# A change to a kernel

A Trainium2 kernel in raw Bass. Each change is traced through the code before it is run; then its result is given, and at the end why.

## The inputs

From the reference program:

~~~python
D_MODEL = 2048
BATCH = 1
SEQ = 512
DEPTH = 1
HEAD_DIM = 64
ATTN_GROUPS = ((128, 1), (512, 4), (2048, 16))
N_ATTN_GROUPS = len(ATTN_GROUPS)
ATTN_HEADS_PER_GROUP = 8
ATTN_HEADS = N_ATTN_GROUPS * ATTN_HEADS_PER_GROUP
ATTN_WIDTH = ATTN_HEADS * HEAD_DIM
ATTN_OUT_WIDTH = ATTN_HEADS_PER_GROUP * HEAD_DIM
ALIBI_MAX_BIAS = 8.0
RWKV_HEADS = 16
RWKV_WIDTH = RWKV_HEADS * HEAD_DIM
DECAY_LORA = 64
ICLR_LORA = 64
GATE_LORA = 160
N_DIRS = 2
N_BRANCHES = 2
RWKV_IN_WIDTH = 3 * RWKV_WIDTH + DECAY_LORA + ICLR_LORA + GATE_LORA
IN_WIDTH = 3 * ATTN_WIDTH + RWKV_IN_WIDTH + N_BRANCHES * D_MODEL
FFN_HIDDEN = -(-8 * D_MODEL // (3 * 256)) * 256
RMS_EPS = 1e-6
GN_EPS = 64e-5
L2_EPS = 1e-12
NEG_INF = -1e30
kernel_name = 'hybrid_dilated_attn_rwkv7_swiglu'
_drawn_inputs = setup_inputs
def setup_inputs(seed: int = 0) -> dict:
    key = jax.random.key(seed)
    ks = jax.random.split(key, 26)
    f32 = jnp.float32
    def nrm(k, shape, scale):
        return jax.random.normal(k, shape, f32) * scale
    L, C = DEPTH, RWKV_WIDTH
    ramp = jnp.linspace(-6.0, -1.0, C, dtype=f32)
    return {
        'x': nrm(ks[0], (BATCH, SEQ, D_MODEL), 1.0),
        'norm1_w': 1.0 + nrm(ks[1], (L, D_MODEL), 0.05),
        'w_in': nrm(ks[2], (L, D_MODEL, IN_WIDTH), D_MODEL ** -0.5),
        'b_gate': nrm(ks[3], (L, N_BRANCHES, D_MODEL), 0.1),
        'q_norm_w': 1.0 + nrm(ks[4], (L, HEAD_DIM), 0.05),
        'k_norm_w': 1.0 + nrm(ks[5], (L, HEAD_DIM), 0.05),
        'shift_mu_prev': jax.random.uniform(ks[6], (L, RWKV_IN_WIDTH), f32, 0.0, 0.5),
        'shift_mu_next': jax.random.uniform(ks[7], (L, RWKV_IN_WIDTH), f32, 0.0, 0.5),
        'decay_w0': ramp + nrm(ks[8], (L, N_DIRS, C), 0.1),
        'decay_w2': nrm(ks[9], (L, N_DIRS, DECAY_LORA, C), 0.5 * DECAY_LORA ** -0.5),
        'iclr_a0': nrm(ks[10], (L, N_DIRS, C), 0.1),
        'iclr_a2': nrm(ks[11], (L, N_DIRS, ICLR_LORA, C), 0.5 * ICLR_LORA ** -0.5),
        'gate_g2': nrm(ks[12], (L, GATE_LORA, C), GATE_LORA ** -0.5),
        'k_k': 0.85 + nrm(ks[13], (L, C), 0.05),
        'k_a': 1.0 + nrm(ks[14], (L, C), 0.05),
        'r_k': nrm(ks[15], (L, RWKV_HEADS, HEAD_DIM), 0.1),
        'ln_x_w': 1.0 + nrm(ks[16], (L, C), 0.05),
        'ln_x_b': nrm(ks[17], (L, C), 0.02),
        'w_branch_attn': nrm(ks[18], (L, ATTN_OUT_WIDTH, D_MODEL), ATTN_OUT_WIDTH ** -0.5),
        'w_branch_rwkv': nrm(ks[19], (L, C, D_MODEL), C ** -0.5),
        'w_out': nrm(ks[20], (L, D_MODEL, D_MODEL), D_MODEL ** -0.5),
        'norm2_w': 1.0 + nrm(ks[21], (L, D_MODEL), 0.05),
        'w_ffn_gate': nrm(ks[22], (L, D_MODEL, FFN_HIDDEN), D_MODEL ** -0.5),
        'w_ffn_up': nrm(ks[23], (L, D_MODEL, FFN_HIDDEN), D_MODEL ** -0.5),
        'w_ffn_down': nrm(ks[24], (L, FFN_HIDDEN, D_MODEL), FFN_HIDDEN ** -0.5),
    }
def setup_inputs(seed=0):
    import zlib
    import numpy as np
    out = dict(_drawn_inputs(seed))
    spreads = {}
    factors = {'b_gate': 4.112,
     'q_norm_w': 8.0,
     'k_norm_w': 8.0,
     'decay_w2': 4.689,
     'iclr_a0': 4.052,
     'k_k': 4.098,
     'k_a': 2.991,
     'ln_x_w': 3.573,
     'ln_x_b': 8.0}
    for name, (base, spread) in spreads.items():
        noise = np.random.default_rng([zlib.crc32(name.encode()), seed]).standard_normal(out[name].shape)
        drawn = base * np.exp(spread * noise) if base else spread * noise
        out[name] = __import__('jax').numpy.asarray(drawn.astype(out[name].dtype))
    for name, factor in factors.items():
        out[name] = (out[name] * factor).astype(out[name].dtype)
    return out
~~~

## The kernel

This version passes the check below. Parts that the changes do not touch are left out, as marked.

~~~python
from contextlib import ExitStack
import numpy as np
import concourse.bass as bass
from concourse import mybir
F32 = mybir.dt.float32
F32R = mybir.dt.float32r
ALU = mybir.AluOpType
ACT = mybir.ActivationFunctionType
AX = mybir.AxisListType
P = 128
SEQ, D_MODEL = 512, 2048
TT = SEQ // P
KD = D_MODEL // P
# ... lines 14 to 22 left out
FFN = 5632
KF = FFN // P
# ... lines 25 to 38 left out
CH = 64
NCH = SEQ // CH
NQ = 4
HALF = 32
PARAMS = {}
# ... lines 44 to 51 left out
N_PARAM_A = PARAMS["w0"][0]
# ... lines 53 to 56 left out
def two_faced(nc, ctx, name, shape):
    with nc.sbuf_tensor(name + "_rounded", shape, F32R) as rounded:
        pass
    return rounded, ctx.enter_context(nc.sbuf_tensor(name + "_plain", shape, F32))
# ... lines 61 to 70 left out
class Step:
    def __init__(self, c, it=0, per=0, outer=0, outer_per=0, loads=0):
        self.c, self.it, self.per, self.outer, self.outer_per = c, it, per, outer, outer_per
        self.slot, self.loads = c % 2, loads
    def count(self, back=0):
# ... lines 76 to 79 left out
def load_slab(sp, g, n, parts):
    if n.c >= 2:
        sp.wait_ge(g.w_lo_ready, n.count(2))
    at = 0
# ... lines 84 to 98 left out
def products(pe, g, n, ks, bank, hi, lo, start=True, stop=True):
# ... lines 100 to 106 left out
def param(g, name, i=0, n=1):
    at = PARAMS[name][0] + i
    return g.params[:, at:at + n]
def scan_masks(pool, g, made_masks):
    c = [0]
    def count(ins):
# ... lines 113 to 118 left out
    count(pool.affine_select(out=sv, in_=sv, compare_op=ALU.not_equal, fill=0.0, base=0,
                             pattern=[[0, NQ], [1, CH]], channel_multiplier=0))
    count(pool.tensor_tensor(g.eyes[:, :], g.ident[:, 0:CH], g.ident[:, CH:2 * CH], ALU.add))
    for j, op in enumerate((ALU.is_gt, ALU.is_ge)):
        count(pool.affine_select(out=g.order[:, j, :], in_=g.order[:, j, :], compare_op=op, fill=0.0, base=CH,
                                 pattern=[[1, CH]], channel_multiplier=-1))
    pool.wait_ge(made_masks, c[0])
    for j, op in enumerate((ALU.is_gt, ALU.is_ge)):
        count(pool.affine_select(out=g.order[0:CH, j, :], in_=g.order[0:CH, j, :], compare_op=op, fill=0.0, base=0,
                                 pattern=[[1, CH]], channel_multiplier=-1))
# ... lines 129 to 167 left out
KH = KD // 2
# ... lines 169 to 214 left out
        for name, which in stages:
# ... lines 216 to 221 left out
def phase_scan(nc, g, a, zt, yt, nb, yb):
    w_in = a["w_in"].rearrange("l (k p) n -> (l p) k n", p=P)
    with ExitStack() as ctx:
        sb = lambda n, s, d=F32: ctx.enter_context(nc.sbuf_tensor(n, s, d))
        sem = nc.alloc_semaphore
# ... lines 227 to 229 left out
        with ExitStack() as early:
            early.enter_context(nc.sbuf_tensor("before_y", [P, 9 * CH], F32))
            y_early = g.y_early = early.enter_context(nc.sbuf_tensor("y_early", [P, 2 * NQ, SEQ], F32))
# ... lines 233 to 246 left out
        low = [sb(f"low{s}", [P, NQ, P]) for s in S2]
# ... lines 248 to 265 left out
        def place(n):
# ... lines 267 to 286 left out
        with nc.Block() as block:
            @block.gpsimd
            def _(pool):
# ... lines 290 to 312 left out
            def _(sp):
                def load(n):
                    s, h, at = place(n)
# ... lines 316 to 333 left out
                for slot in SLOTS:
# ... lines 335 to 337 left out
                    if 0 <= v < NUNIT:
# ... lines 339 to 341 left out
                        if s == 1:
# ... lines 343 to 345 left out
                            for z in S2:
                                src = nb[it % 4, z].rearrange("q (e i) t -> (q e) i t", e=2)
                                for hb in range(2):
                                    at = 8 * (2 * hb + z)
# ... lines 350 to 360 left out
                    if slot % 2 and 0 <= slot + 1 < NUNIT:
# ... lines 362 to 365 left out
                        for s in S2:
# ... lines 367 to 371 left out
                            for hb in range(2):
                                src = yb[it % 2, 8 * (2 * hb + s):8 * (2 * hb + s) + 8, :].rearrange("(q e) (i t) -> e i q t", e=2, t=HALF)
                                for e in range(2):
                                    at = CH * e + HALF * hb
                                    sp.dma_start(d_bd[s][at:at + HALF, :, at:at + HALF], src[e]).then_inc(d_landed[s], 16)
                            for e in range(2):
                                at = CH * e
# ... lines 379 to 386 left out
                    if 0 <= u < NUNIT:
                        s, h, at = place(u)
# ... lines 389 to 404 left out
            def _(act):
# ... lines 406 to 411 left out
                def high(h):
                    if h >= PRE_RAW:
                        act.wait_ge(w_landed[place_of(h, RING)], 16 * ((h - PRE_RAW) // RING + 1))
                    if h >= RING - 1:
                        act.wait_ge(w_used, h - RING + 2)
                    act.copy(hi_half(h), raw_half(w_raw, h)).then_inc(hi_ready, 1)
# ... lines 418 to 489 left out
            def _(dve):
# ... lines 491 to 603 left out
            def _(pe):
# ... lines 605 to 706 left out
                for slot in SLOTS:
                    at, b = tiles_before(slot), bonus_in(slot)
                    c, left = slab_end(slot)
                    for name, which in PE_SLOT:
# ... lines 711 to 716 left out
                        if name in GATE_SHARE:
                            for at in range(at, tiles_after(slot, name)):
                                gate_tile(at, bonuses)
                            at = tiles_after(slot, name)
# ... lines 721 to 734 left out
ATT_PER_PAIR = 6
# ... lines 736 to 742 left out
NLOUT = 4
# ... lines 744 to 759 left out
    p, which = divmod(x - Q0, 3)
# ... lines 761 to 849 left out
def phase_project(nc, g, a, zt, oat):
    w_in = a["w_in"].rearrange("l (k p) n -> (l p) k n", p=P)
    NP = ATTN_HPG // 2
    H = ATTN_HPG
    NH = 2 * N_SLOT
    with ExitStack() as ctx:
        sb = lambda n, s, d=F32: ctx.enter_context(nc.sbuf_tensor(n, s, d))
        ps = lambda n, s: ctx.enter_context(nc.psum_tensor(n, s, F32))
        sem = nc.alloc_semaphore
# ... lines 859 to 914 left out
        def rows(name, src, n):
            at = PARAMS[name][0]
            t, at = (rows_a, at) if at < N_PARAM_A else (rows_b, at - N_PARAM_A)
# ... lines 918 to 921 left out
        for nm, key in (("mu_prev", "shift_mu_prev"), ("mu_next", "shift_mu_next")):
            rows(nm, a[key][:, 0:26 * P].rearrange("l (k p) -> (l k) p", p=P), 26)
            at = PARAMS[nm][0] + 26
            row_loads.append((rows_a[at:at + 1, 0:32], a[key][:, 26 * P:26 * P + 32]))
        for nm, key in (("qn", "q_norm_w"), ("kn", "k_norm_w")):
            at = PARAMS[nm][0]
# ... lines 928 to 947 left out
        with nc.Block() as block:
            @block.sync
            def _(sp):
                def weights(h):
# ... lines 952 to 955 left out
                    col, k = slab_rows(h // 2)[0], (h % 2) * KH
# ... lines 957 to 973 left out
                for t in range(TT):
                    sp.dma_start(x_tok[:, t, :], a["x"][0, t * P:(t + 1) * P, :]).then_inc(x_landed[t], 16)
                    if t == 0:
                        sp.wait_ge(zeroed, 2)
                        dst, src = row_loads[0]
# ... lines 979 to 983 left out
                for s in range(N_SLOT + 2):
# ... lines 985 to 998 left out
                    j, at = divmod(s - A0, ATT_PER_PAIR)
# ... lines 1000 to 1046 left out
            def _(pool):
# ... lines 1048 to 1070 left out
            def _(act):
                def high(h):
                    if h < NH + PRE_HI:
                        act.wait_ge(w_landed[h % RING], 16 * (h // RING + 1))
                        if h >= RING - 1:
                            act.wait_ge(w_used, h - RING + 2)
                        act.copy(hi_half(h), raw_half(w_raw, h)).then_inc(hi_ready, 1)
# ... lines 1078 to 1097 left out
                for s in range(N_SLOT):
                    for name, n in pro_act(s):
# ... lines 1100 to 1107 left out
                        elif name == "take_v0":
                            act.wait_ge(made, PE_DONE["turn_v0", n])
                            act.copy(v_tok[0][:, :, :], pt_ps[:, 0:7, :]).then_inc(taken_act, 1)
                        elif name == "take_v12":
                            act.wait_ge(made, PE_DONE["turn_v12", n])
                            act.copy(v_tok[1][:, :, :], pt_ps[:, 0:4, :])
                            act.copy(v_tok[2][:, :, :], pt_ps[:, 4:8, :]).then_inc(taken_act, 1)
# ... lines 1115 to 1119 left out
                        elif name == "take_p":
                            act.wait_ge(made, PE_DONE["turn_p", n])
                            nb = 8 if att_unit(n)[1] == 0 else 4
                            act.copy(p_t[:, 0:nb, :], pt_ps[:, 0:nb, :]).then_inc(taken_act, 1)
# ... lines 1124 to 1167 left out
                        elif name == "job":
                            kind, z, p = LORA_JOBS[n]
                            src, dst = two_banks(sc_ps)[n % 2], lout[:, n % NLOUT, :]
# ... lines 1171 to 1173 left out
                            if kind == "g":
                                act.copy(dst, src).then_inc(taken_act, 1)
                            else:
                                act.activation(dst, src, ACT.Sigmoid, bias=param(g, "w0" if kind == "w" else "a0", z * 8 + p)).then_inc(taken_act, 1)
# ... lines 1178 to 1181 left out
            def _(dve):
# ... lines 1183 to 1196 left out
                def scale(t):
                    at = 0 if t < TT - 1 else D_MODEL // 2
                    dve.wait_ge(rstd_ready, t + 1)
                    dve.tensor_scalar(x_tok[:, t, at:D_MODEL], x_tok[:, t, at:D_MODEL], rstd[:, t:t + 1], None, ALU.mult).then_inc(scaled_dve, 1)
                def low_h(k):
                    dve.wait_ge(high_ready, k + 1)
                    dve.scalar_tensor_tensor(out=g.h_lo[:, k, :], in0=turn_banks[k % 2][:, :], scalar=param(g, "norm1", k),
                                             in1=g.h_hi[:, k, :].bitcast(F32), op0=ALU.mult, op1=ALU.subtract).then_inc(low_ready, 1)
# ... lines 1205 to 1226 left out
                for s in range(N_SLOT + 1):
                    for name, n in pro_dve(s):
                        if name in ("shift", "take"):
                            dve.wait_ge(w_used, 2 * n + 2)
                            src, rows = bank[n % 2], P
# ... lines 1232 to 1240 left out
                            if name == "take":
                                dve.tensor_copy(o[:, :], src[:, :]).then_inc(taken_dve, 1)
# ... lines 1243 to 1324 left out
                        elif name == "less_top":
# ... lines 1326 to 1329 left out
                            dve.tensor_tensor(m_row[n], m_row[n], m_top, ALU.subtract).then_inc(taken_dve, 1)
# ... lines 1331 to 1352 left out
            def _(pe):
# ... lines 1354 to 1396 left out
                for s in range(1, N_SLOT):
                    k = 0
                    for name, n, tiles in pro_pe(s):
# ... lines 1400 to 1406 left out
                        elif name == "job":
                            kind, z, p = LORA_JOBS[n]
                            o, c = two_banks(sc_ps)[n % 2], slice(p * P, (p + 1) * P)
                            pe.wait_ge(taken_dve, DVE_DONE["low", 4 if kind == "g" else 2])
# ... lines 1411 to 1488 left out
BT = 4
NBLK = KF // BT
NPART = KF
RSLOT = 4
MULTS = ("a12b21", "a11b11", "s1t1", "s2t2", "s3t3", "s4b22", "a22t4")
SUMS = ("t1", "t2", "t3", "t4")
FIRST_PART = 4
CHAIN_BEFORE = {"a12b21": None, "a11b11": None, "s1t1": "a12b21", "s2t2": "a11b11", "s3t3": "s2t2", "s4b22": "s1t1", "a22t4": "s3t3"}
FRESH = ("a12b21", "a11b11", "s1t1")
IN_Y = ("a12b21", "s1t1", "s4b22")
LEFT_OF = {"a11b11": 0, "a22t4": 1, "a12b21": 2, "s1t1": 3, "s2t2": 4, "s3t3": 5, "s4b22": 6}
GOES_TO = {"a12b21": (0, 0), "a11b11": (0, 0), "s1t1": (1, 1), "s2t2": (0, 1), "s3t3": (1, 1), "s4b22": (0, 1), "a22t4": (1, 0)}
def part_of(q):
    return q // 2, MULTS[:FIRST_PART] if q % 2 == 0 else MULTS[FIRST_PART:]
def parts_before(t):
    q = max(t - BT, 0)
    return len(MULTS) * (q // 2) + FIRST_PART * (q % 2)
def slab_unit(t, u):
    return 4 * t + parts_before(t) + u
def mult_unit(n, x):
    j = MULTS.index(x)
    q = 2 * n + (j >= FIRST_PART)
# ... lines 1511 to 1523 stand in the diff
    w_b = a["w_branch_rwkv"].rearrange("l (k p) n -> (l p) k n", p=P)
    w_o = a["w_out"].rearrange("l (k p) n -> (l p) k n", p=P)
    w_g = a["w_ffn_gate"].rearrange("l (k p) n -> (l p) k n", p=P)
    w_u = a["w_ffn_up"].rearrange("l (k p) n -> (l p) k n", p=P)
    w_d = a["w_ffn_down"].rearrange("l (k p) n -> (l p) k n", p=P)
    KA, KB = ATTN_HPG * HEAD_DIM // P, RW // P
    SB, SO = KD, 2 * KD
    HT = SEQ // 2
    NCHUNK = 2 * NBLK
    with ExitStack() as ctx:
        sem = nc.alloc_semaphore
        bank = [ctx.enter_context(nc.psum_tensor(f"f_bank{i}", [P, SEQ], F32)) for i in range(8)]
        hid, plain = two_faced(nc, ctx, "hid", [P, 22, SEQ])
        def lefts(v):
            return v.rearrange("p a n -> p (a n)").rearrange("p (q i n) -> p q i n", q=2, i=len(MULTS))
        hid_plain, sum_plain = plain[:, 14:18, :], plain[:, 18:20, :].rearrange("p a n -> p (a n)")
# ... lines 1540 to 1543 left out
        NP = NPAIR
        sums, y_back, bonus, gate = (g.act_plain[:, k * NP:(k + 1) * NP, :] for k in range(4))
        def wkv(p, n=1):
            t, at = (g.y_early, p) if p < NQ else (sums, p - NQ)
            return t[:, at:at + n, :] if n > 1 else t[:, at, :]
        def backward(p):
            return g.y_early[:, NQ + p, :] if p < NQ else y_back[:, p, :]
        gate_b = g.act_plain[:, KD:2 * KD, :]
# ... lines 1552 to 1564 left out
        act_hi, act_lo = g.act_hi, g.act_lo
        (merged_ready, mhi_ready, mlo_ready, part_ready, gated, mix_used, x2_ready, sq_ready, made_x2, s_ready, root, chain,
         h2hi_ready, h2lo_ready, diag_ready, spread, scaled, upped, sig_ready, gs_ready, hid_ready, turned) = (sem("f_" + n) for n in (
             "merged_ready", "mhi_ready", "mlo_ready", "part_ready", "gated", "mix_used", "x2_ready", "sq_ready", "made_x2",
             "s_ready", "root", "chain", "h2hi_ready", "h2lo_ready", "diag_ready", "spread", "scaled", "upped", "sig_ready", "gs_ready", "hid_ready",
             "turned"))
        slab_landed = [sem(f"f_slab_landed{i}") for i in range(2)]
        right_landed = {x: sem("f_landed_" + x) for x in ("w21", "w11", "w12", "w22")}
# ... lines 1573 to 1579 stand in the diff
        xin_landed = [sem(f"f_xin_landed{i}") for i in range(NX)]
        out_stored = sem("f_out_stored")
        (w_ready, mean_made, d_ready, gsq_ready, var_made, gs_done, groot, gchain, gy_ready, bc_made, gn_chain, go_ready, ohi_ready,
# ... lines 1583 to 1591 left out
            return Step(SO + q, loads=FEWER)
        def unit_of(v, i):
            return v[i // 2][:, KH * (i % 2):KH * (i % 2) + KH, :]
# ... lines 1595 to 1600 stand in the diff
        def high(r):
            return unit_of(g.w_hi, r % RSLOT)
        def low(r):
            return unit_of(g.w_lo, r % RSLOT)
        def wait_slot(e, r):
            if r >= RSLOT:
# ... lines 1607 to 1613 stand in the diff
            return v[:, p, i:i + n, :].rearrange("p i n -> p (i n)")
        def by_tokens(c, t):
            return x2[:, 4 * c:4 * c + 4, t * P:(t + 1) * P]
# ... lines 1617 to 1628 left out
        with nc.Block() as block:
            @block.sync
            def _(sp):
# ... lines 1632 to 1678 left out
                for q in range(KD):
                    n = outp(q)
                    c, i = divmod(q, 4)
                    sp.wait_ge(g.w_lo_ready, n.count(2))
# ... lines 1683 to 1690 left out
                def slab_load(t, u):
# ... lines 1692 to 1694 left out
                    else:
                        sp.wait_ge(g.w_lo_ready, outp(KD - 2).count())
                    w, k = (w_g, w_u)[u // 2], KH * (u % 2)
# ... lines 1698 to 1712 stand in the diff
                        sp.wait_ge(chain, 4)
                    b, c = divmod(n, 2)
                    k, col = BT * b + (x[1] == "2"), (2 * (x[2] == "2") + c) * SEQ
                    sp.dma_start(wide(right_raw(place)).rearrange("p (q n) -> p q n", q=2), w_d[:, k:k + 3:2, col:col + SEQ]).then_inc(right_landed[x], 16)
                for u in range(4):
                    slab_load(0, u)
                for t in range(KF + BT):
                    if t + 1 < KF:
                        slab_load(t + 1, 0)
                        slab_load(t + 1, 1)
                    n, odd = divmod(t - BT + 1, 2)
                    if not odd and 0 <= n < NCHUNK:
                        for x in ("w21", "w11", "w12", "w22"):
                            right_load(n, x)
                    if t + 1 < KF:
                        slab_load(t + 1, 2)
                        slab_load(t + 1, 3)
                for c in range(2):
                    for x in ("a11b11", "s3t3", "s4b22", "a22t4"):
                        for i in range(2):
                            half, right = GOES_TO[x]
                            t, cols = 2 * (1 - half) + i, 2 * right + c
                            sp.wait_ge(x2_ready, KD + 2 * mult_count(NCHUNK - 2 + c, x) + i - 1)
# ... lines 1736 to 1739 left out
            def _(pe):
                def branch_slab(m):
# ... lines 1742 to 1746 left out
                    hi, lo = (g.oa_hi, g.oa_lo) if m < SB else (g.or_hi, g.or_lo)
                    wh, wl, n = branch_tiles(g.w_hi, m), branch_tiles(g.w_lo, m), branch_place(m)[3]
                    for k in range(n):
                        pe.matmul(bank[m % 4][:, :], wl[:, k, :], hi[:, k, :], start=k == 0, stop=False)
                        pe.matmul(bank[m % 4][:, :], wh[:, k, :], lo[:, k, :], start=False, stop=False)
# ... lines 1752 to 1790 left out
                for q in range(KD):
                    st = outp(q)
                    c, i = divmod(q, 4)
                    pe.wait_ge(g.w_lo_ready, st.count())
# ... lines 1795 to 1818 left out
                def slab_step(t, u, k, stop):
                    r = slab_unit(t, u)
                    o, wh, wl, kk = bank[6 + u // 2][:, :], high(r), low(r), KH * (u % 2) + k
                    pe.matmul(o, wl[:, k, :], act_hi[:, kk, :], start=kk == 0, stop=False)
                    pe.matmul(o, wh[:, k, :], act_lo[:, kk, :], start=False, stop=False)
                    return pe.matmul(o, wh[:, k, :], act_hi[:, kk, :], start=False, stop=stop)
# ... lines 1825 to 1830 left out
                def slab(t, u):
                    slab_ready(t, u)
                    for k in range(KH):
                        ins = slab_step(t, u, k, u % 2 == 1 and k == KH - 1)
                    ins.then_inc(unit_used, 1)
                def mult_bank(x, i):
                    return bank[(4 if x in IN_Y else 0) + i][:, :]
                def mult(n, x):
                    r = mult_unit(n, x)
# ... lines 1840 to 1847 stand in the diff
                            pe.wait_ge(x2_ready, KD + 2 * mult_count(n, before) + i - 1)
                        elif n:
                            pe.wait_ge(x2_ready, KD + 2 * mult_count(n - 1, "s4b22" if x in IN_Y else "a22t4") + i - 1)
                        o = mult_bank(x, i)
                        for p in range(2):
                            ah, al, cols = left_hi[:, p, j, i * P:(i + 1) * P], left_lo[:, p, j, i * P:(i + 1) * P], slice(p * SEQ, (p + 1) * SEQ)
# ... lines 1854 to 1856 left out
                        ins.then_inc(mult_made if i == 0 else unit_used, 1)
                for m in range(4):
                    turn_x2(m)
                for u in range(2):
                    slab_ready(0, u)
                    for kk in range(KH):
                        k = KH * u + kk
# ... lines 1864 to 1867 left out
                    ins.then_inc(unit_used, 1)
# ... lines 1869 to 1876 left out
                for k in range(4, KH):
                    ins = slab_step(0, 2, k, False)
                ins.then_inc(unit_used, 1)
                slab(0, 3)
                for t in range(1, KF + BT):
# ... lines 1882 to 1884 left out
                    if t >= BT:
                        n, mults = part_of(t - BT)
# ... lines 1887 to 1889 left out
            def _(act):
                def high_branch(m):
                    load, _, i, _ = branch_place(m)
# ... lines 1893 to 1896 left out
                    act.copy(branch_tiles(g.w_hi, m), branch_tiles(g.w_raw, m)).then_inc(g.w_hi_ready, 1)
# ... lines 1898 to 1912 left out
                def high_merged(m):
                    act.wait_ge(merged_ready, m + 1)
                    act.copy(act_hi[:, m, :], merged[m % 4]).then_inc(mhi_ready, 1)
# ... lines 1916 to 1918 left out
                for k in range(KA):
                    act.copy(g.oa_hi[:, k, :], oa_f[:, k, :]).then_inc(oa_high, 1)
# ... lines 1921 to 1940 left out
                for p in range(NP):
# ... lines 1942 to 1945 left out
                    act.copy(g.or_hi[:, p, :], go[p % 2]).then_inc(ohi_ready, 1)
# ... lines 1947 to 1969 left out
                def high_slab(t, u):
                    j, r = 4 * t + u, slab_unit(t, u)
                    act.wait_ge(slab_landed[j % 2], 16 * (j // 2 + 1))
                    wait_slot(act, r)
                    act.copy(high(r), slab_raw(j % 2)).then_inc(slab_high, 1)
                for u in range(2):
                    high_slab(0, u)
                act.wait_ge(g.w_used, outp(KD - 1).count())
                for k in range(KD):
                    act.wait_ge(turned, k + 1)
                    act.activation(act_hi[:, k, :], bank[k % 4][:, :], ACT.Copy, scale=param(g, "norm2", k)).then_inc(h2hi_ready, 1)
# ... lines 1981 to 1984 left out
                        square_x2(3)
                def high_right(n, x):
                    r, y = mult_unit(n, x), RIGHT_OF[x]
                    if y in SUMS:
                        act.wait_ge(right_summed, sum_count(n, y))
                    else:
                        act.wait_ge(right_landed[y], 16 * (n + 1))
                    wait_slot(act, r)
                    act.copy(wide(high(r)), wide(right_raw(raw_places(n)[y]))).then_inc(right_high, 1)
# ... lines 1994 to 2011 stand in the diff
                        sigmoid(t)
                        high_slab(t + 1, 2)
# ... lines 2014 to 2025 stand in the diff
            @block.gpsimd
            def _(pool):
# ... lines 2028 to 2039 left out
                def low_branch(m):
# ... lines 2041 to 2043 left out
                    pool.tensor_tensor(branch_tiles(g.w_lo, m), branch_tiles(g.w_raw, m), branch_tiles(g.w_hi, m).bitcast(F32),
                                       ALU.subtract).then_inc(g.w_lo_ready, 1)
# ... lines 2046 to 2050 left out
                def low_merged(m):
                    pool.wait_ge(mhi_ready, m + 1)
                    pool.tensor_tensor(act_lo[:, m, :], merged[m % 4], act_hi[:, m, :].bitcast(F32), ALU.subtract).then_inc(mlo_ready, 1)
# ... lines 2054 to 2059 left out
                for p in range(NP):
                    low_branch(9 + p)
                    pool.wait_ge(ohi_ready, p + 1)
                    pool.tensor_tensor(g.or_lo[:, p, :], go[p % 2], g.or_hi[:, p, :].bitcast(F32), ALU.subtract).then_inc(olo_ready, 1)
# ... lines 2064 to 2074 left out
                def low_slab(t, u):
                    j, r = 4 * t + u, slab_unit(t, u)
                    pool.wait_ge(slab_high, j + 1)
                    wait_slot(pool, r)
                    pool.tensor_tensor(low(r), slab_raw(j % 2), high(r).bitcast(F32), ALU.subtract).then_inc(slab_low, 1)
# ... lines 2080 to 2082 left out
                pool.wait_ge(sel_ready, 7)
                pool.wait_ge(s_ready, 1)
                pool.tensor_tensor(rs2[:, 0:TT], ms2, neg_half, ALU.pow).then_inc(root, 1)
# ... lines 2086 to 2091 stand in the diff
                    dve.wait_ge(g.w_used, m + 1)
                    dve.wait_ge(mix_ready, m + 1)
                    dve.tensor_tensor(part[:, m, :], part[:, m, :], bank[m % 4][:, :], ALU.mult).then_inc(part_done, 1)
# ... lines 2095 to 2118 left out
                for k in range(KA):
                    dve.wait_ge(oa_high, k + 1)
                    dve.tensor_tensor(g.oa_lo[:, k, :], oa_f[:, k, :], g.oa_hi[:, k, :].bitcast(F32), ALU.subtract).then_inc(oa_ready, 1)
# ... lines 2122 to 2165 left out
                for n in range(KD):
# ... lines 2167 to 2169 left out
                    else:
                        dve.wait_ge(g.w_used, outp(4 * c + 3).count())
# ... lines 2172 to 2174 left out
                for k in range(KD):
                    dve.wait_ge(h2hi_ready, k + 1)
                    dve.scalar_tensor_tensor(out=act_lo[:, k, :], in0=bank[k % 4][:, :], scalar=param(g, "norm2", k),
                                             in1=act_hi[:, k, :].bitcast(F32), op0=ALU.mult, op1=ALU.subtract).then_inc(h2lo_ready, 1)
# ... lines 2179 to 2198 left out
                def gate_out(t):
                    dve.wait_ge(unit_used, slab_unit(t, 1) + 1)
                    dve.wait_ge(sig_ready, t)
                    dve.tensor_tensor(gate_f, bank[6][:, :], r_one, ALU.mult).then_inc(scaled, 1)
                def gate_times(t):
                    dve.wait_ge(sig_ready, t + 1)
                    dve.tensor_tensor(t_sb, sig, bank[6][:, :], ALU.mult).then_inc(gs_ready, 1)
                def up_out(t):
                    dve.wait_ge(unit_used, slab_unit(t, 3) + 1)
                    dve.wait_ge(gs_ready, t + 1)
                    dve.tensor_tensor(t_sb, t_sb, bank[7][:, :], ALU.mult).then_inc(upped, 1)
                    dve.wait_ge(upped, t + 1)
                    dve.tensor_tensor(hid_plain[:, t % BT, :], t_sb, r_two, ALU.mult).then_inc(hid_ready, 1)
# ... lines 2212 to 2221 stand in the diff
                    dve.wait_ge(left_chain, done + 1)
# ... lines 2223 to 2233 stand in the diff
                    wait_slot(dve, r)
                    dve.tensor_tensor(wide(low(r)), wide(right_raw(raw_places(n)[y])), wide(high(r)).bitcast(F32), ALU.subtract).then_inc(right_low, 1)
                def right_sum(n, y):
                    place = raw_places(n)
# ... lines 2238 to 2244 stand in the diff
                        dve.wait_ge(right_summed, sum_count(n, y) - 1)
                    o, i0, i1 = (wide(right_raw(place[v])) for v in (o, i0, i1))
                    dve.tensor_tensor(o, i0, i1, ALU.subtract).then_inc(right_summed, 1)
                def take(n, x):
                    half, right = GOES_TO[x]
                    for i in range(2):
                        e = KD + 2 * mult_count(n, x) + i - 2
                        if i == 0:
                            dve.wait_ge(mult_made, mult_count(n, x))
                        else:
                            dve.wait_ge(unit_used, mult_unit(n, x) + 1)
                        dve.wait_ge(x2_ready, e - 1)
                        v = by_tokens(2 * right + n % 2, 2 * (1 - half) + i)
                        o = bank[(4 if x in IN_Y else 0) + i][:, :].rearrange("p (m f) -> p m f", f=P)
                        dve.tensor_tensor(v, v, o, ALU.add).then_inc(x2_ready, 1)
                for t in range(KF + BT):
                    if t < BT:
                        gate_out(t)
                        gate_times(t)
# ... lines 2264 to 2299 stand in the diff
        zt = nc.dram_tensor("zt", [ROW_END, SEQ], F32, kind="Internal").ap()
        yt = nc.dram_tensor("yt", [2, RW, SEQ], F32, kind="Internal").ap()
        nb = nc.dram_tensor("nb", [4, 2, NQ, P, CH], F32, kind="Internal").ap()
        yb = nc.dram_tensor("yb", [2, HALF, HALF * HALF], F32, kind="Internal").ap()
        sb = lambda n, s, d=F32: ctx.enter_context(nc.sbuf_tensor(n, s, d))
# ... lines 2305 to 2309 left out
        with ExitStack() as c1:
            g.h_hi = c1.enter_context(nc.sbuf_tensor("h_hi", [P, KD, SEQ], F32R))
            g.h_lo = c1.enter_context(nc.sbuf_tensor("h_lo", [P, KD, SEQ], F32R))
            g.ring_lo, g.ring_raw = two_faced(nc, c1, "ring_w", [P, RING * KH, P])
            g.ring_hi = c1.enter_context(nc.sbuf_tensor("ring_w_hi", [P, (RING - 1) * KH, P], F32R))
# ... lines 2315 to 2332 left out
        act, g.act_plain = two_faced(nc, ctx, "act", [P, 2 * KD, SEQ])
        g.act_hi, g.act_lo = act[:, 0:KD, :], act[:, KD:2 * KD, :]
# ... lines 2335 to 2353 left out
~~~

## The check

Each version is built for the chip and then run in the instruction-level simulator with its race detector on. The run must end, and the outputs must be finite and agree with the reference within bounds. A version can fail by a data race, a semaphore race, a deadlock, NaN or inf, wrong values, a read of memory that it has not written, or a refusal by the build. The simulator fills memory that was never written with NaN and refuses most reads of bytes that still belong to an earlier tile.

## Change 1, to the kernel above

~~~diff
--- before.py
+++ after.py
@@ -1511,13 +1511,24 @@
     return 4 * min(q + BT + 1, KF) + len(MULTS) * n + j
 def mult_count(n, x):
     return len(MULTS) * n + MULTS.index(x) + 1
+def low_done(n, x):
+    if n < LATE:
+        return False, mult_count(n, x)
+    if x in LATE_POOL:
+        return True, len(LATE_POOL) * (n - LATE) + LATE_POOL.index(x) + 1
+    return False, len(MULTS) * LATE + len(LATE_DVE) * (n - LATE) + LATE_DVE.index(x) + 1
 def sum_count(n, x):
     return len(SUMS) * n + SUMS.index(x) + 1
 def raw_places(n):
     w21, w11, w12, w22 = range(4)
     for _ in range(n):
         w21, w11, w12, w22 = w12, w22, w11, w21
+    if n == 2 * NBLK - 1:
+        w21, w11, w12, w22 = range(4, 8)
     return {"w21": w21, "w11": w11, "w12": w12, "w22": w22, "t1": w11, "t2": w11, "t3": w12, "t4": w21}
+LATE = 2 * NBLK - 2
+LATE_POOL = ("a12b21", "a11b11", "s3t3", "s4b22")
+LATE_DVE = tuple(x for x in MULTS if x not in LATE_POOL)
 RIGHT_OF = {"a12b21": "w21", "a11b11": "w11", "s1t1": "t1", "s2t2": "t2", "s3t3": "t3", "s4b22": "w22", "a22t4": "t4"}
 def phase_output(nc, g, a, zt, yt, oat, out):
     w_a = a["w_branch_attn"].rearrange("l (k p) n -> (l p) k n", p=P)
@@ -1573,7 +1584,7 @@
         slab_high, slab_low, unit_used = sem("f_slab_high"), sem("f_slab_low"), sem("f_unit_used")
         right_high, right_low, right_summed = sem("f_right_high"), sem("f_right_low"), sem("f_right_summed")
         left_summed, left_chain, left_high, left_low = (sem("f_left_" + n) for n in ("summed", "chain", "high", "low"))
-        mult_made = sem("f_mult_made")
+        mult_made, late_low = sem("f_mult_made"), sem("f_late_low")
         z_landed = [sem(f"f_z_landed{i}") for i in range(4)]
         zb_landed = [sem(f"f_zb_landed{i}") for i in range(NP)]
         dg_ready, lifted, bg_ready = sem("g_dg_ready"), sem("g_lifted"), sem("g_bg_ready")
@@ -1595,6 +1606,8 @@
         def slab_raw(i):
             return unit_of(g.w_raw, i)
         def right_raw(i):
+            if i >= 4:
+                return g.act_plain[:, KH + 2 * (i - 4):KH + 2 * (i - 4) + 2, :] if i < 6 else g.act_plain[:, KD + KH + 2 * (i - 6):KD + KH + 2 * (i - 6) + 2, :]
             return (unit_of(g.w_raw, 2), unit_of(g.w_raw, 3), plain[:, 20:22, :], g.after_oa[:, 6:8, :])[i]
         def wide(v):
             return v.rearrange("p a n -> p (a n)")
@@ -1607,7 +1620,13 @@
                 e.wait_ge(unit_used, r - RSLOT + 1)
             else:
                 e.wait_ge(g.w_used, outp(KD - 2 + r // 2).count())
-        left_hi, left_lo = lefts(hid[:, 0:7, :]), lefts(hid[:, 7:14, :])
+        def left_pair(b):
+            if b == NBLK - 1:
+                return lefts(act_hi[:, 0:7, :]), lefts(act_lo[:, 0:7, :])
+            return lefts(hid[:, 0:7, :]), lefts(hid[:, 7:14, :])
+        def wait_low(e, n, x):
+            by_pool, count = low_done(n, x)
+            e.wait_ge(late_low if by_pool else right_low, count)
         def left_first(p):
             return wide(hid_plain[:, 2 * p:2 * p + 2, :])
         def left_part(v, p, i, n):
@@ -1698,15 +1717,17 @@
                     sp.dma_start(slab_raw(j % 2), w[:, k:k + KH, t * P:(t + 1) * P]).then_inc(slab_landed[j % 2], 16)
                 def right_load(n, x):
                     place = raw_places(n)[x]
-                    if n:
+                    if n == NCHUNK - 1:
+                        sp.wait_ge(unit_used, slab_unit(KF - 1, 3) + 1)
+                    elif n:
                         if x == "w21":
-                            sp.wait_ge(right_low, mult_count(n - 1, "s3t3"))
+                            wait_low(sp, n - 1, "s3t3")
                         elif x == "w11":
-                            sp.wait_ge(right_low, mult_count(n - 1, "s4b22"))
+                            wait_low(sp, n - 1, "s4b22")
                         elif x == "w12":
                             sp.wait_ge(right_summed, sum_count(n - 1, "t4"))
                         else:
-                            sp.wait_ge(right_low, mult_count(n - 1, "a22t4"))
+                            wait_low(sp, n - 1, "a22t4")
                     elif place < 2:
                         sp.wait_ge(g.w_lo_ready, outp(KD - 1).count())
                     else:
@@ -1840,8 +1861,9 @@
                     b, c = divmod(n, 2)
                     if c == 0 and x == MULTS[0]:
                         pe.wait_ge(left_low, 4 * (b + 1))
-                    pe.wait_ge(right_low, mult_count(n, x))
+                    wait_low(pe, n, x)
                     wh, wl, j = wide(high(r)), wide(low(r)), LEFT_OF[x]
+                    left_hi, left_lo = left_pair(b)
                     for i in range(2):
                         before = CHAIN_BEFORE[x]
                         if before is not None:
@@ -1994,18 +2016,21 @@
                 def sigmoid(t):
                     act.wait_ge(scaled, t + 1)
                     act.activation(sig, gate_f, ACT.Sigmoid).then_inc(sig_ready, 1)
-                def high_left(b):
-                    act.wait_ge(hid_ready, BT * (b + 1))
-                    if b:
+                def high_first(b, p):
+                    act.wait_ge(hid_ready, BT * b + 2 * p + 2)
+                    if b == NBLK - 1:
+                        act.wait_ge(unit_used, slab_unit(KF - 1, 2) + 1)
+                    elif b:
                         act.wait_ge(unit_used, mult_unit(2 * b - 1, MULTS[-1]) + 1)
-                    for p in range(2):
-                        act.copy(left_part(left_hi, p, 0, 3), left_first(p)[:, HT:4 * HT]).then_inc(left_high, 1)
-                    for p in range(2):
-                        act.wait_ge(left_summed, 2 * b + p + 1)
-                        act.copy(left_part(left_hi, p, 3, 4), sum_plain).then_inc(left_high, 1)
+                    act.copy(left_part(left_pair(b)[0], p, 0, 3), left_first(p)[:, HT:4 * HT]).then_inc(left_high, 1)
+                def high_sums(b, p):
+                    act.wait_ge(left_summed, 2 * b + p + 1)
+                    act.copy(left_part(left_pair(b)[0], p, 3, 4), sum_plain).then_inc(left_high, 1)
                 for t in range(KF + BT):
-                    if t >= BT and t % BT == 0:
-                        high_left(t // BT - 1)
+                    if t >= BT and t % BT == 0 and t < KF:
+                        for p in range(2):
+                            high_first(t // BT - 1, p)
+                            high_sums(t // BT - 1, p)
                     if t < BT:
                         high_slab(t + 1, 0)
                         high_slab(t + 1, 1)
@@ -2014,12 +2039,20 @@
                         high_slab(t + 1, 3)
                         continue
                     n, mults = part_of(t - BT)
-                    for x in mults[:2]:
-                        high_right(n, x)
+                    if t != KF:
+                        high_right(n, mults[0])
+                        high_right(n, mults[1])
                     if t < KF:
                         sigmoid(t)
                     for x in mults[2:]:
                         high_right(n, x)
+                    if t == KF - 1:
+                        high_first(NBLK - 1, 0)
+                        high_sums(NBLK - 1, 0)
+                        high_right(n + 1, MULTS[0])
+                        high_first(NBLK - 1, 1)
+                        high_sums(NBLK - 1, 1)
+                        high_right(n + 1, MULTS[1])
                     if t + 1 < KF:
                         for u in range(4):
                             high_slab(t + 1, u)
@@ -2086,6 +2119,12 @@
                 for t in range(1, KF):
                     for u in range(4):
                         low_slab(t, u)
+                for n in range(LATE, NCHUNK):
+                    for x in LATE_POOL:
+                        r, y = mult_unit(n, x), RIGHT_OF[x]
+                        pool.wait_ge(right_high, mult_count(n, x))
+                        wait_slot(pool, r)
+                        pool.tensor_tensor(wide(low(r)), wide(right_raw(raw_places(n)[y])), wide(high(r)).bitcast(F32), ALU.subtract).then_inc(late_low, 1)
             @block.vector
             def _(dve):
                 def gate_attn(m):
@@ -2212,10 +2251,9 @@
                 def left_sums(b, p):
                     v, s1, s2, s3, s4 = left_first(p), *(sum_plain[:, i * HT:(i + 1) * HT] for i in range(4))
                     a2, a1, b2, b1 = (v[:, i * HT:(i + 1) * HT] for i in range(4))
-                    if p == 0:
-                        dve.wait_ge(hid_ready, BT * (b + 1))
+                    dve.wait_ge(hid_ready, BT * b + 2 * p + 2)
                     if b or p:
-                        dve.wait_ge(left_low, 4 * b + (3 if p else 0))
+                        dve.wait_ge(left_low, 4 * b + 2 * p)
                     done = 3 * (2 * b + p)
                     dve.tensor_tensor(s1, a2, b2, ALU.add).then_inc(left_chain, 1)
                     dve.tensor_tensor(s3, a1, a2, ALU.subtract).then_inc(left_chain, 1)
@@ -2223,11 +2261,11 @@
                     dve.tensor_tensor(s2, s1, a1, ALU.subtract).then_inc(left_chain, 1)
                     dve.wait_ge(left_chain, done + 3)
                     dve.tensor_tensor(s4, b1, s2, ALU.subtract).then_inc(left_summed, 1)
-                def low_left(b, i):
-                    p = i % 2
-                    dve.wait_ge(left_high, 4 * b + i + 1)
-                    src, at, k = (left_first(p)[:, HT:4 * HT], 0, 3) if i < 2 else (sum_plain, 3, 4)
-                    dve.tensor_tensor(left_part(left_lo, p, at, k), src, left_part(left_hi, p, at, k).bitcast(F32), ALU.subtract).then_inc(left_low, 1)
+                def low_left(b, p, sums):
+                    dve.wait_ge(left_high, 4 * b + 2 * p + sums + 1)
+                    src, at, k = (sum_plain, 3, 4) if sums else (left_first(p)[:, HT:4 * HT], 0, 3)
+                    hi, lo = left_pair(b)
+                    dve.tensor_tensor(left_part(lo, p, at, k), src, left_part(hi, p, at, k).bitcast(F32), ALU.subtract).then_inc(left_low, 1)
                 def low_right(n, x):
                     r, y = mult_unit(n, x), RIGHT_OF[x]
                     dve.wait_ge(right_high, mult_count(n, x))
@@ -2238,7 +2276,9 @@
                     o, i0, i1, used, other = {"t1": ("t1", "w12", "w11", "a11b11", "w12"), "t2": ("t2", "w22", "t1", "s1t1", "w22"),
                                               "t3": ("t3", "w22", "w12", None, None), "t4": ("t4", "w21", "t2", "s2t2", None)}[y]
                     if used is not None:
-                        dve.wait_ge(right_low, mult_count(n, used))
+                        wait_low(dve, n, used)
+                    if y == "t4":
+                        wait_low(dve, n, "a12b21")
                     if other is not None:
                         dve.wait_ge(right_landed[other], 16 * (n + 1))
                     if y != "t1":
@@ -2264,36 +2304,64 @@
                         up_out(t)
                         continue
                     b = t // BT - 1
+                    if t >= KF:
+                        continue
                     if t % BT == 0:
                         left_sums(b, 0)
-                        low_left(b, 0)
-                        low_left(b, 1)
-                        low_left(b, 2)
+                        low_left(b, 0, 0)
+                        low_left(b, 0, 1)
                         left_sums(b, 1)
+                        low_left(b, 1, 0)
                     n, mults = part_of(t - BT)
                     first = (t - BT) % 2 == 0
                     if not first:
                         right_sum(n, "t4")
                     low_right(n, mults[0])
                     if t % BT == 0:
-                        low_left(b, 3)
+                        low_left(b, 1, 1)
                     low_right(n, mults[1])
                     if first:
                         right_sum(n, "t1")
-                    if t < KF:
-                        gate_out(t)
+                    gate_out(t)
                     low_right(n, mults[2])
                     if first:
                         right_sum(n, "t2")
                         right_sum(n, "t3")
-                    if t < KF:
-                        gate_times(t)
+                    gate_times(t)
                     if first:
                         low_right(n, mults[3])
-                    if t < KF:
+                    if t < KF - 1:
                         up_out(t)
-                    for x in mults:
-                        take(n, x)
+                        for x in mults:
+                            take(n, x)
+                        continue
+                    left_sums(b + 1, 0)
+                    low_left(b + 1, 0, 0)
+                    low_left(b + 1, 0, 1)
+                    up_out(t)
+                    left_sums(b + 1, 1)
+                    take(n, mults[0])
+                    low_left(b + 1, 1, 0)
+                    low_left(b + 1, 1, 1)
+                    take(n, mults[1])
+                    right_sum(n + 1, "t1")
+                    take(n, mults[2])
+                for n in range(LATE, NCHUNK):
+                    low_right(n, "s1t1")
+                    right_sum(n, "t2")
+                    take(n, "a12b21")
+                    low_right(n, "s2t2")
+                    right_sum(n, "t3")
+                    take(n, "a11b11")
+                    right_sum(n, "t4")
+                    take(n, "s1t1")
+                    low_right(n, "a22t4")
+                    take(n, "s2t2")
+                    take(n, "s3t3")
+                    take(n, "s4b22")
+                    if n + 1 < NCHUNK:
+                        right_sum(n + 1, "t1")
+                    take(n, "a22t4")
 def build(nc, a, out):
     g = Shared()
     with ExitStack() as ctx:
~~~

### Trace

Step 1. The hunks in order.
- `low_done`, `LATE`, `LATE_POOL` and `LATE_DVE` are new. `raw_places(21)` gives places 4..7.
- Semaphore `late_low` is new.
- `right_raw(4..7)` are windows of `g.act_plain`.
- `left_pair(10)` puts the last left factors in `act_hi`/`act_lo[:, 0:7]`. `wait_low` picks the semaphore.
- `right_load`: the last chunk waits only for `unit_used`.
- PE `mult` uses `wait_low` and `left_pair`.
- ACT `high_left` becomes `high_first`/`high_sums`. The block 10 work moves to t = 43.
- Pool gets a tail loop of low halves.
- DVE: new `left_low` counts, a new wait in `right_sum` for t4, a t = 43 tail and a loop over n = 20, 21.

Step 2. Constants: `KF` = 44, `BT` = 4, `NBLK` = 11, `NCHUNK` = 22, `LATE` = 20, `KH` = 8. slab_unit(43,2) = 172 + 137 + 2 = 311 and slab_unit(43,3) = 312. mult_unit(19,"a22t4") = 176 + 133 + 6 = 315 and mult_unit(20,"a12b21") = 316. The numbering has no gap.

Step 3. Do the new windows overlap live data? Places 4 and 5 are planes 8:12 of `act_plain`, and 6 and 7 are planes 24:28. `left_pair(10)` is planes 0:7 and 16:23. Each window holds 2 × 512 = 1024 elements, as a unit does. The last readers of kk 0..7 are the matmuls of slab(43,2), and `high_first(10, p)` waits `slab_unit(KF - 1, 2) + 1`. DVE's low write follows through `left_high`. Planes 8..15 and 24..31 are last read by slab(43,3), and the load waits 313. The data areas are disjoint and ordered.

Step 4. Left counts. ACT increments `left_high` in the order first 0, sums 0, first 1, sums 1. `low_left` waits 4b + 2p + sums + 1, which matches. `left_sums(b,1)` waits `left_low` at 4b + 2, which is the low of sums 0, so `sum_plain` is free. For b = 10, p = 0 the wait is `hid_ready` 42, met by up_out(41). For p = 1 it is 44, and up_out(43) stands before left_sums(10,1). PE waits 44 on `left_low`. All agree.

Step 5. Low counts. `right_low` stands at 140 after n = 19. The DVE part of n = 20 gives 141..143 and n = 21 gives 144..146. `low_done` computes 140 + 3(n − 20) + index + 1. Pool gives `late_low` 1..8 in the order s3t3 and s4b22 after the first two, as `LATE_POOL` has it. ACT emits `right_high` in `MULTS` order: a12b21 and a11b11 of n = 20 at t = 43, the `t != KF` guard skips them at t = 44, and s1t1 and s2t2 follow. Each count names one product.

Step 6. Can the moved work deadlock? At t = 43 DVE's low_left(10,0,0) needs ACT past high_right(19,"a22t4"), slot wait 312, and slab(43,2). Both need only work issued before up_out(43). low_left(10,1,0) needs high_right(20,"a12b21"), whose slot wait is 313, met by slab(43,3), and whose load waits `right_low` for s3t3 of 19, done at the start of DVE's t = 43. high_right(20,"a11b11") needs unit 313, PE's s3t3(19), whose predecessor take ran at t = 42. Then right_sum(20,"t1") waits for Pool's low of a11b11, which can run.

Step 7. In the tail, right_sum(21,"t1") needs the low of a11b11(21), r = 324, waiting for unit 320 = s3t3(20); take(20,"s3t3") stands earlier. low_right(20,"a22t4"), r = 322, needs unit 318 = s1t1(20), taken just before. No cycle appears.

Step 8. Pool now reads raw places that DVE overwrites. t1 overwrites w11 after `wait_low(dve, n, "a11b11")`. t4 overwrites w21 after the added `wait_low(dve, n, "a12b21")`. t2 follows the low of s1t1. t3 writes w12, which no product reads unsummed. Pool's operands are all SBUF, so they are legal, and each place is loaded or summed before `right_high`.

Step 9. What went away with the old waits of right_load(21, ...)? Before, w21 of chunk n waited for the low of s3t3 of n − 1. That low depends on t3, after t2 and t1, and on the whole ring order. ACT's high a12b21(n − 1), with its wait `right_landed["w21"]` ≥ 16n, comes earlier in that order. The old wait thus also ensured that the previous DMA on the same semaphore had landed and that its wait was over. The new branch is `sp.wait_ge(unit_used, slab_unit(KF - 1, 3) + 1)`, which is 313.

Step 10. Does 313 imply that chunk 20's loads landed? SP at t = 43 issues right_load(20, w21, w11, w12, w22), the last after `right_low` ≥ 140, a product of chunk 19. At t = 44 nothing is issued (`t + 1 < KF` is false and the parity is odd). At t = 45 the wait for 313 needs only slab(43,3), unit 312. No chunk 20 product has a unit below 316. No wait on `right_landed` for chunk 20 lies behind either condition: ACT's first one is in high_right(20,"a12b21"), after high_right(19,"a22t4") in ACT order, and nothing leads from it to SP.

Step 11. The numbers for w22: load 20 raises `f_landed_w22` from 320 to 336, and load 21 raises it to 352. The two are issued with only three other loads between them and no effective wait. right_sum(20,"t2") and high_right(20,"s4b22") wait for 336. Increments of load 21 may supply part of that while load 20 still has engines outstanding. The same holds for w21, w11 and w12. Does one SP queue order them? The Trainium skill's DMA page says completion is not FIFO per issuing engine, and that two DMAs in flight sharing one semaphore can let a wait pass before the first has fully landed. The question does not close: the separate data places protect the bytes but not the count.

Step 12. Could printed code order it otherwise? `right_landed` has one semaphore per name, `{x: sem("f_landed_" + x) ...}`, with no parity. The full new branch of `right_load` is printed and holds no second wait. The suspicion stands.

Step 13. Weighing. Data placement, left counts, low counts and slot waits hold on the printed lines. The unordered reuse of the four `f_landed_*` semaphores is present in the dependency graph on every schedule. The stale reads it allows would be the same fault showing later. The forecast is a semaphore race on the `right_landed` waits of chunk 20. Some chance of passing remains if the detector treats one queue's completions as ordered.

Verdict before the run: it fails with a semaphore race (chance of passing: 17 in 100).

### Result

The version failed with a semaphore race.

~~~text
SemaphoreRace: SP (I-18271) increments semaphore 132:f_landed_w21 from 336 to 352 and is not ordered after Activation (I-28213)'s wait for it >= 336, which can be met by SP (I-18263) (incremented it to 336) and also by this update: on hardware the wait may pass after either.
~~~

## Trying a fix

Steps 9 to 11 found it: SP's load of w21 for chunk 21 (336 to 352) waits only for `unit_used` at 313, so it is unordered against Activation's wait for 336. All four names need chunk 20's load landed first; an SP wait at `16 * n` supplies that.

~~~diff
--- before.py
+++ after.py
@@ -1720,4 +1720,5 @@
                     if n == NCHUNK - 1:
                         sp.wait_ge(unit_used, slab_unit(KF - 1, 3) + 1)
+                        sp.wait_ge(right_landed[x], 16 * n)
                     elif n:
                         if x == "w21":
~~~

For n = 21 the new wait is 336, which only the loads up to chunk 20 can supply. Each later increment is then ordered after the ones that the chunk 20 waits on ACT and DVE counted. No deadlock follows, since SP has already issued all four loads of chunk 20. No count, semaphore or space changes. What remains is a data race or a wrong count in the new tail that this fault hid. Chance of passing: 86 in 100.

The patched version passed the check.

The run confirms that the landing wait closes the fault for all four names and that no second one hid behind it; the patched version was not run on a chip. It cures the fault, and gives up any overlap of a name's chunk 21 load with its chunk 20 load. "All four names need chunk 20's load landed first" is too strong: a second semaphore for each name, taken by parity, would also be safe.

## Why change 1 failed

The message reports an increment that is not ordered after a wait that does not count it. For a wait for at least a count, such an increment is safe when it is ordered after that wait, or after the increments that the wait counted; the patch supplies the second order. Before the change, w21 of the last chunk waited for the low of s3t3 of the chunk before, which lies behind that chunk's landing wait.

A chip could be harmed too (not run). The Trainium skill's DMA page says that two DMAs in flight on one semaphore can let a wait pass before the first has landed, giving stale reads.

The trace in hindsight. The forecast before the first run was right, and by the real cause. Steps 9 to 11 decided it, and the counts that step 11 gives for w22 and extends to w21 agree with the message.

These numbers hold on recount: units 311, 312, 315, 316, 320 and 318, and the `right_low` counts 140 and 141 to 146. The placements and counts closed in steps 3 to 8 stand in the patched version, so the check accepts them.

To carry over. When a load is moved earlier into a fresh buffer, check its completion semaphore as well as its bytes: the old wait on the buffer may also have kept the previous load's wait on the same semaphore ahead of the new increment.
